# Ordering of the Vector engine's set-up writes at the start of the convolution stage, against the normalisation stage before it

A Trainium2 kernel in raw Bass, reviewed for correctness before it was run.

## The reference

~~~python
import jax, jax.numpy as jnp
from jax import lax
import numpy as np
D_MODEL = 1024
BATCH = 1
SEQ = 1024
DEPTH = 2
N_MIXERS = 2
PLE_DIM = 256
EPS = 1e-6
NEG_BIG = -1e30
A_HEADS = 16
A_KV_HEADS = 4
A_GROUP = A_HEADS // A_KV_HEADS
A_HEAD_DIM = D_MODEL // A_HEADS
A_WIDTH = A_HEADS * A_HEAD_DIM
A_KV_WIDTH = A_KV_HEADS * A_HEAD_DIM
A_IN = A_WIDTH + 2 * A_KV_WIDTH + A_WIDTH
WINDOW = 128
BLOCK = 128
B_HEADS = 16
B_NOPE = 64
B_ROPE = 32
B_VDIM = 64
B_WIDTH = B_HEADS * B_VDIM
Q_LORA = 384
KV_LORA = 256
B_IN = Q_LORA + KV_LORA + B_ROPE + B_WIDTH
ROPE_THETA = 10000.0
Q_BLOCK = 128
N_A = (DEPTH + 1) // 2
N_B = DEPTH // 2
def rms_norm(x, g):
    xf = x.astype(jnp.float32)
    y = xf * lax.rsqrt(jnp.mean(xf * xf, axis=-1, keepdims=True) + EPS)
    return (y * g.astype(jnp.float32)).astype(x.dtype)
def alibi_slopes(n):
    return 2.0 ** (-8.0 * jnp.arange(1, n + 1, dtype=jnp.float32) / n)
def rotate(x, cos, sin):
    half = x.shape[-1] // 2
    x1, x2 = x[..., :half], x[..., half:]
    return jnp.concatenate([x1 * cos - x2 * sin, x1 * sin + x2 * cos], axis=-1)
def windowed_gqa(u, w_in, sink, w_out):
    B_, S, _ = u.shape
    nb = S // BLOCK
    proj = u @ w_in
    q, k, v, z = jnp.split(proj, [A_WIDTH, A_WIDTH + A_KV_WIDTH, A_WIDTH + 2 * A_KV_WIDTH], axis=-1)
    q = q.reshape(B_, nb, BLOCK, A_KV_HEADS, A_GROUP, A_HEAD_DIM).swapaxes(0, 1)
    k = k.reshape(B_, S, A_KV_HEADS, A_HEAD_DIM)
    v = v.reshape(B_, S, A_KV_HEADS, A_HEAD_DIM)
    pad = ((0, 0), (BLOCK, BLOCK), (0, 0), (0, 0))
    kp = jnp.pad(k, pad)
    vp = jnp.pad(v, pad)
    scale = A_HEAD_DIM ** -0.5
    slopes = alibi_slopes(A_HEADS).reshape(A_KV_HEADS, A_GROUP)
    sink_l = sink.astype(jnp.float32).reshape(A_KV_HEADS, A_GROUP)
    qi = jnp.arange(BLOCK)
    kj = jnp.arange(3 * BLOCK)
    rel = (kj[None, :] - BLOCK) - qi[:, None]
    dist = jnp.abs(rel).astype(jnp.float32)
    in_window = jnp.abs(rel) <= WINDOW
    def block_fn(args):
        q_blk, b = args
        start = b * BLOCK
        k_blk = lax.dynamic_slice_in_dim(kp, start, 3 * BLOCK, axis=1)
        v_blk = lax.dynamic_slice_in_dim(vp, start, 3 * BLOCK, axis=1)
        s_pos = start - BLOCK + kj
        valid = in_window & ((s_pos >= 0) & (s_pos < S))[None, :]
        logits = jnp.einsum('bqkgd,bskd->bkgqs', q_blk, k_blk).astype(jnp.float32) * scale
        logits = logits - slopes[:, :, None, None] * dist
        logits = jnp.where(valid, logits, NEG_BIG)
        sink_col = jnp.broadcast_to(sink_l[None, :, :, None, None], logits.shape[:-1] + (1,))
        probs = jax.nn.softmax(jnp.concatenate([logits, sink_col], axis=-1), axis=-1)[..., :-1]
        return jnp.einsum('bkgqs,bskd->bqkgd', probs.astype(v_blk.dtype), v_blk)
    o = lax.map(block_fn, (q, jnp.arange(nb)))
    o = o.swapaxes(0, 1).reshape(B_, S, A_WIDTH)
    return (o * jax.nn.silu(z)) @ w_out
def mla(u, w_in, q_norm, w_qb, kv_norm, w_kvb, w_out):
    B_, S, _ = u.shape
    nb = S // Q_BLOCK
    proj = u @ w_in
    cq, ckv, k_rope, z = jnp.split(proj, [Q_LORA, Q_LORA + KV_LORA, Q_LORA + KV_LORA + B_ROPE], axis=-1)
    q = (rms_norm(cq, q_norm) @ w_qb).reshape(B_, S, B_HEADS, B_NOPE + B_ROPE)
    q_nope, q_rope = q[..., :B_NOPE], q[..., B_NOPE:]
    kv = (rms_norm(ckv, kv_norm) @ w_kvb).reshape(B_, S, B_HEADS, B_NOPE + B_VDIM)
    k_nope, v = kv[..., :B_NOPE], kv[..., B_NOPE:]
    half = B_ROPE // 2
    inv_freq = ROPE_THETA ** (-jnp.arange(half, dtype=jnp.float32) / half)
    ang = jnp.arange(S, dtype=jnp.float32)[:, None] * inv_freq[None, :]
    cos, sin = jnp.cos(ang).astype(u.dtype), jnp.sin(ang).astype(u.dtype)
    q_rope = rotate(q_rope, cos[:, None, :], sin[:, None, :])
    k_rope = rotate(k_rope, cos, sin)
    scale = (B_NOPE + B_ROPE) ** -0.5
    qn = q_nope.reshape(B_, nb, Q_BLOCK, B_HEADS, B_NOPE).swapaxes(0, 1)
    qr = q_rope.reshape(B_, nb, Q_BLOCK, B_HEADS, B_ROPE).swapaxes(0, 1)
    def block_fn(args):
        qn_b, qr_b = args
        logits = (jnp.einsum('bqhd,bshd->bhqs', qn_b, k_nope)
                  + jnp.einsum('bqhr,bsr->bhqs', qr_b, k_rope)).astype(jnp.float32) * scale
        probs = jax.nn.softmax(logits, axis=-1)
        return jnp.einsum('bhqs,bshd->bqhd', probs.astype(v.dtype), v)
    o = lax.map(block_fn, (qn, qr)).swapaxes(0, 1).reshape(B_, S, B_WIDTH)
    return (o * jax.nn.silu(z)) @ w_out
def first_inputs(seed: int = 0) -> dict:
    key = jax.random.key(seed)
    ks = jax.random.split(key, 18)
    f32 = jnp.float32
    nrm = lambda k, shape, s: jax.random.normal(k, shape, f32) * s
    gain = lambda k, shape: 1.0 + 0.05 * jax.random.normal(k, shape, f32)
    return {
        "x": jax.random.normal(ks[0], (BATCH, SEQ, D_MODEL), f32),
        "p": jax.random.normal(ks[1], (DEPTH, BATCH, SEQ, PLE_DIM), f32),
        "norm_g": gain(ks[2], (DEPTH, D_MODEL)),
        "a_w_in": nrm(ks[3], (N_A, D_MODEL, A_IN), D_MODEL ** -0.5),
        "a_sink": nrm(ks[4], (N_A, A_HEADS), 1.0),
        "a_w_out": nrm(ks[5], (N_A, A_WIDTH, D_MODEL), A_WIDTH ** -0.5),
        "b_w_in": nrm(ks[6], (N_B, D_MODEL, B_IN), D_MODEL ** -0.5),
        "b_q_norm": gain(ks[7], (N_B, Q_LORA)),
        "b_w_qb": nrm(ks[8], (N_B, Q_LORA, B_HEADS * (B_NOPE + B_ROPE)), Q_LORA ** -0.5),
        "b_kv_norm": gain(ks[9], (N_B, KV_LORA)),
        "b_w_kvb": nrm(ks[10], (N_B, KV_LORA, B_HEADS * (B_NOPE + B_VDIM)), KV_LORA ** -0.5),
        "b_w_out": nrm(ks[11], (N_B, B_WIDTH, D_MODEL), B_WIDTH ** -0.5),
        "ple_w": nrm(ks[12], (DEPTH, PLE_DIM, D_MODEL), PLE_DIM ** -0.5),
        "ple_norm_g": gain(ks[13], (DEPTH, D_MODEL)),
        "ple_w_gate": nrm(ks[14], (DEPTH, D_MODEL, D_MODEL), D_MODEL ** -0.5),
        "final_norm_g": gain(ks[15], (D_MODEL,)),
    }
def first_block(x, p, norm_g, a_w_in, a_sink, a_w_out, b_w_in, b_q_norm, b_w_qb,
              b_kv_norm, b_w_kvb, b_w_out, ple_w, ple_norm_g, ple_w_gate, final_norm_g):
    h = x
    for i in range(DEPTH):
        u = rms_norm(h, norm_g[i])
        j = i // N_MIXERS
        if i % N_MIXERS == 0:
            y = windowed_gqa(u, a_w_in[j], a_sink[j], a_w_out[j])
        else:
            y = mla(u, b_w_in[j], b_q_norm[j], b_w_qb[j], b_kv_norm[j], b_w_kvb[j], b_w_out[j])
        h = h + y
        gate = jax.nn.sigmoid(rms_norm(h, ple_norm_g[i]) @ ple_w_gate[i])
        h = h + (p[i] @ ple_w[i]) * gate
    return rms_norm(h, final_norm_g)
DEPTH_2 = 1
SSM_HEADDIM = 64
SSM_HEADS = 16
SSM_INNER = SSM_HEADS * SSM_HEADDIM
SSM_GROUPS = 2
SSM_HPG = SSM_HEADS // SSM_GROUPS
SSM_STATE = 64
CONV_K = 4
CHUNK = 128
CONV_DIM = SSM_INNER + 2 * SSM_GROUPS * SSM_STATE
ATT_HEADS = 8
ATT_HEADDIM = 128
ATT_INNER = ATT_HEADS * ATT_HEADDIM
N_BRANCHES = 2
IN_SPLITS = (SSM_INNER, CONV_DIM, SSM_HEADS, ATT_INNER, ATT_INNER, ATT_INNER, ATT_INNER, ATT_HEADS, N_BRANCHES * D_MODEL)
IN_COLS = int(sum(IN_SPLITS))
def _rmsnorm(x, w):
    xf = x.astype(jnp.float32)
    y = xf * lax.rsqrt(jnp.mean(xf * xf, axis=-1, keepdims=True) + EPS)
    return (y * w.astype(jnp.float32)).astype(x.dtype)
def _causal_depthwise_conv(u, w, b):
    ch = u.shape[-1]
    out = lax.conv_general_dilated(
        u, w[:, None, :].astype(u.dtype), window_strides=(1,), padding=[(CONV_K - 1, 0)],
        dimension_numbers=("NWC", "WIO", "NWC"), feature_group_count=ch)
    return out + b.astype(u.dtype)
def _ssd_branch(z, xbc, dt_raw, conv_w, conv_b, dt_bias, a_log, d_skip, ssm_norm_w):
    bsz, s, _ = xbc.shape
    g, r, p, n = SSM_GROUPS, SSM_HPG, SSM_HEADDIM, SSM_STATE
    nc = s // CHUNK
    xbc = jax.nn.silu(_causal_depthwise_conv(xbc, conv_w, conv_b))
    xs, bm, cm = jnp.split(xbc, [SSM_INNER, SSM_INNER + g * n], axis=-1)
    xs = xs.reshape(bsz, s, g, r, p)
    dt = jax.nn.softplus(dt_raw.astype(jnp.float32) + dt_bias.astype(jnp.float32)).reshape(bsz, s, g, r)
    a = dt * (-jnp.exp(a_log.astype(jnp.float32))).reshape(g, r)
    xdt = xs.astype(jnp.float32) * dt[..., None]
    xc = xdt.reshape(bsz, nc, CHUNK, g, r, p)
    bc = bm.astype(jnp.float32).reshape(bsz, nc, CHUNK, g, n)
    cc = cm.astype(jnp.float32).reshape(bsz, nc, CHUNK, g, n)
    ac = a.reshape(bsz, nc, CHUNK, g, r).transpose(0, 3, 4, 1, 2)
    a_cs = jnp.cumsum(ac, axis=-1)
    tril = jnp.tril(jnp.ones((CHUNK, CHUNK), dtype=bool))
    seg = a_cs[..., :, None] - a_cs[..., None, :]
    lmat = jnp.exp(jnp.where(tril, seg, -jnp.inf))
    cb = jnp.einsum("bclgn,bcsgn->bgcls", cc, bc)
    y_diag = jnp.einsum("bgrcls,bcsgrp->bclgrp", cb[:, :, None] * lmat, xc)
    decay_states = jnp.exp(a_cs[..., -1:] - a_cs)
    states = jnp.einsum("bclgn,bgrcl,bclgrp->bcgrpn", bc, decay_states, xc)
    states = jnp.concatenate([jnp.zeros_like(states[:, :1]), states], axis=1)
    cs = jnp.cumsum(jnp.pad(a_cs[..., -1], ((0, 0), (0, 0), (0, 0), (1, 0))), axis=-1)
    tril_c = jnp.tril(jnp.ones((nc + 1, nc + 1), dtype=bool))
    decay_chunk = jnp.exp(jnp.where(tril_c, cs[..., :, None] - cs[..., None, :], -jnp.inf))
    new_states = jnp.einsum("bgrzc,bcgrpn->bzgrpn", decay_chunk, states)
    prev_states = new_states[:, :-1]
    y_off = jnp.einsum("bclgn,bcgrpn,bgrcl->bclgrp", cc, prev_states, jnp.exp(a_cs))
    y = (y_diag + y_off).reshape(bsz, s, g, r, p) + d_skip.astype(jnp.float32).reshape(g, r)[..., None] * xs.astype(jnp.float32)
    y = y.reshape(bsz, s, SSM_INNER).astype(z.dtype)
    return _rmsnorm(y * jax.nn.silu(z), ssm_norm_w)
def _fox_branch(q, k, v, z, f_logit, b_f):
    bsz, s, _ = q.shape
    nb = s // Q_BLOCK
    q = q.reshape(bsz, s, ATT_HEADS, ATT_HEADDIM).transpose(0, 2, 1, 3)
    k = k.reshape(bsz, s, ATT_HEADS, ATT_HEADDIM).transpose(0, 2, 1, 3)
    v = v.reshape(bsz, s, ATT_HEADS, ATT_HEADDIM).transpose(0, 2, 1, 3)
    log_f = jax.nn.log_sigmoid(f_logit.astype(jnp.float32) + b_f.astype(jnp.float32))
    f_cum = jnp.cumsum(log_f, axis=1).transpose(0, 2, 1)
    scale = ATT_HEADDIM ** -0.5
    qb = q.reshape(bsz, ATT_HEADS, nb, Q_BLOCK, ATT_HEADDIM).transpose(2, 0, 1, 3, 4)
    fq = f_cum.reshape(bsz, ATT_HEADS, nb, Q_BLOCK).transpose(2, 0, 1, 3)
    qpos = jnp.arange(s, dtype=jnp.int32).reshape(nb, Q_BLOCK)
    kpos = jnp.arange(s, dtype=jnp.int32)
    def one_block(args):
        qi, fi, pi = args
        logits = jnp.einsum("bhqd,bhkd->bhqk", qi, k).astype(jnp.float32) * scale
        logits = logits + fi[..., :, None] - f_cum[..., None, :]
        logits = jnp.where(pi[:, None] >= kpos[None, :], logits, -jnp.inf)
        probs = jax.nn.softmax(logits, axis=-1).astype(v.dtype)
        return jnp.einsum("bhqk,bhkd->bhqd", probs, v)
    o = lax.map(one_block, (qb, fq, qpos))
    o = o.transpose(1, 0, 3, 2, 4).reshape(bsz, s, ATT_INNER)
    return o * jax.nn.silu(z)
def second_inputs(seed: int = 0) -> dict:
    key = jax.random.key(seed)
    ks = jax.random.split(key, 20)
    d = D_MODEL
    x = jax.random.normal(ks[0], (BATCH, SEQ, d), jnp.float32)
    c = jax.random.normal(ks[1], (BATCH, d), jnp.float32)
    w_ada = jax.random.normal(ks[2], (d, 3 * d), jnp.float32) * d ** -0.5 * 0.5
    b_ada = jax.random.normal(ks[3], (3 * d,), jnp.float32) * 0.01
    norm_w = 1.0 + 0.05 * jax.random.normal(ks[4], (d,), jnp.float32)
    w_in = jax.random.normal(ks[5], (d, IN_COLS), jnp.float32) * d ** -0.5
    conv_w = jax.random.normal(ks[6], (CONV_K, CONV_DIM), jnp.float32) * 0.5
    conv_b = jax.random.normal(ks[7], (CONV_DIM,), jnp.float32) * 0.02
    dt0 = jnp.exp(jax.random.uniform(ks[8], (SSM_HEADS,), jnp.float32, np.log(1e-3), np.log(1e-1)))
    dt_bias = dt0 + jnp.log(-jnp.expm1(-dt0))
    a_log = jnp.log(jax.random.uniform(ks[9], (SSM_HEADS,), jnp.float32, 1.0, 16.0))
    d_skip = 1.0 + 0.1 * jax.random.normal(ks[10], (SSM_HEADS,), jnp.float32)
    ssm_norm_w = 1.0 + 0.05 * jax.random.normal(ks[11], (SSM_INNER,), jnp.float32)
    b_f = jnp.linspace(1.0, 6.0, ATT_HEADS, dtype=jnp.float32) + 0.1 * jax.random.normal(ks[12], (ATT_HEADS,), jnp.float32)
    b_gate = jax.random.normal(ks[13], (N_BRANCHES * d,), jnp.float32) * 0.01
    w_proj_ssm = jax.random.normal(ks[14], (SSM_INNER, d), jnp.float32) * SSM_INNER ** -0.5
    w_proj_att = jax.random.normal(ks[15], (ATT_INNER, d), jnp.float32) * ATT_INNER ** -0.5
    w_out = jax.random.normal(ks[16], (d, d), jnp.float32) * d ** -0.5
    final_norm_w = 1.0 + 0.05 * jax.random.normal(ks[17], (d,), jnp.float32)
    return {"x": x, "c": c, "w_ada": w_ada, "b_ada": b_ada, "norm_w": norm_w, "w_in": w_in,
            "conv_w": conv_w, "conv_b": conv_b, "dt_bias": dt_bias, "a_log": a_log, "d_skip": d_skip,
            "ssm_norm_w": ssm_norm_w, "b_f": b_f, "b_gate": b_gate, "w_proj_ssm": w_proj_ssm,
            "w_proj_att": w_proj_att, "w_out": w_out, "final_norm_w": final_norm_w}
def second_block(x, c, w_ada, b_ada, norm_w, w_in, conv_w, conv_b, dt_bias, a_log, d_skip,
              ssm_norm_w, b_f, b_gate, w_proj_ssm, w_proj_att, w_out, final_norm_w):
    ada = jax.nn.silu(c) @ w_ada + b_ada
    shift, scale, gate = jnp.split(ada, 3, axis=-1)
    offsets = [int(o) for o in np.cumsum(IN_SPLITS)[:-1]]
    for _ in range(DEPTH_2):
        h = _rmsnorm(x, norm_w) * (1.0 + scale[:, None, :]) + shift[:, None, :]
        proj = jnp.einsum("bsd,de->bse", h, w_in)
        z_ssm, xbc, dt_raw, q, k, v, z_att, f_logit, g_logit = jnp.split(proj, offsets, axis=-1)
        y_ssm = _ssd_branch(z_ssm, xbc, dt_raw, conv_w, conv_b, dt_bias, a_log, d_skip, ssm_norm_w)
        y_att = _fox_branch(q, k, v, z_att, f_logit, b_f)
        g_ssm, g_att = jnp.split(jax.nn.sigmoid(g_logit + b_gate), N_BRANCHES, axis=-1)
        merged = g_ssm * jnp.einsum("bse,ed->bsd", y_ssm, w_proj_ssm) + g_att * jnp.einsum("bse,ed->bsd", y_att, w_proj_att)
        x = x + gate[:, None, :] * jnp.einsum("bsd,de->bse", merged, w_out)
    return _rmsnorm(x, final_norm_w)
def setup_inputs(seed=0):
    out = dict(first_inputs(seed))
    for name, value in second_inputs(seed + 1).items():
        if name != "x":
            out[name + "_2"] = value
    return out
def reference(
    x, p, norm_g, a_w_in, a_sink, a_w_out, b_w_in, b_q_norm, b_w_qb, b_kv_norm, b_w_kvb,
    b_w_out, ple_w, ple_norm_g, ple_w_gate, final_norm_g, c_2, w_ada_2, b_ada_2, norm_w_2,
    w_in_2, conv_w_2, conv_b_2, dt_bias_2, a_log_2, d_skip_2, ssm_norm_w_2, b_f_2, b_gate_2,
    w_proj_ssm_2, w_proj_att_2, w_out_2, final_norm_w_2,
):
    x = first_block(
        x, p, norm_g, a_w_in, a_sink, a_w_out, b_w_in, b_q_norm, b_w_qb, b_kv_norm, b_w_kvb,
        b_w_out, ple_w, ple_norm_g, ple_w_gate, final_norm_g,
    )
    return second_block(
        x, c_2, w_ada_2, b_ada_2, norm_w_2, w_in_2, conv_w_2, conv_b_2, dt_bias_2, a_log_2,
        d_skip_2, ssm_norm_w_2, b_f_2, b_gate_2, w_proj_ssm_2, w_proj_att_2, w_out_2,
        final_norm_w_2,
    )
_drawn_inputs = setup_inputs
def setup_inputs(seed=0):
    import zlib
    import numpy as np
    out = dict(_drawn_inputs(seed))
    spreads = {}
    factors = {'norm_g': 4.57,
     'a_sink': 45.376,
     'b_q_norm': 8.0,
     'b_kv_norm': 8.0,
     'ple_norm_g': 4.572,
     'b_ada_2': 7.773,
     'norm_w_2': 4.378,
     'conv_b_2': 25.476,
     'd_skip_2': 38.096,
     'ssm_norm_w_2': 6.324,
     'b_gate_2': 31.485}
    for name, (base, spread) in spreads.items():
        noise = np.random.default_rng([zlib.crc32(name.encode()), seed]).standard_normal(out[name].shape)
        drawn = base * np.exp(spread * noise) if base else spread * noise
        out[name] = __import__('jax').numpy.asarray(drawn.astype(out[name].dtype))
    for name, factor in factors.items():
        out[name] = (out[name] * factor).astype(out[name].dtype)
    return out
~~~

## The kernel before

This version failed with a data race:

~~~text
RaceCondition: Single-core race (core 0)
WRITE(t112_18678) without proper synchronization with prior op READ(t28_76) which is DVE instruction #1909, but this WRITE is only synchronized with DVE instructions through #1892.
Prior Instruction I-17987 : DVE TensorScalarPtr out=[dt.float32@t24_72_set+7168:[[8192, 128], [1, 512]]] in=[dt.float32@t24_72_set+7168:[[8192, 128], [1, 512]], dt.float32@t11_59_set+39:[[175, 128], [1, 1]], dt.float32@t28_76_set:[[1024, 128], [1, 512]]] op0=AluOpType.mult reverse0=False op1=AluOpType.mult reverse1=False apply_transpose=False is_tensor_scalar_addr=False is_scalar_tensor_tensor=True is_tensor_tensor_scan=False negate_second_output=False  update:S[s_x2_out]++1
Current Instruction I-18679 : DVE Memset out=[dt.float32@t112_18678_set:[[1024, 64], [1, 1024]]] mode=Const constant=0 
~~~

Parts that the change does not touch are left out, as marked.

~~~python
from contextlib import ExitStack
import concourse.bass as bass
from concourse import mybir
F32 = mybir.dt.float32
F32R = mybir.dt.float32r
ALU = mybir.AluOpType
ACT = mybir.ActivationFunctionType
AX = mybir.AxisListType.X
P = 128
T = 1024
H = 512
EPS = 1e-6
NEG = -1e30
A_KV = 4
B_HEADS = 16
B_SCALE = 96.0 ** -0.5
C_SCALE = 128.0 ** -0.5
Z_SSM, XBC, DT, Q_ATT, K_ATT, V_ATT, Z_ATT, F_ATT, G_LOG = 0, 1024, 2304, 2320, 3344, 4368, 5392, 6416, 6424
PLE_ORDER = [("gate", 0), ("ple", 0)] + [(nm, n) for n in range(1, 6) for nm in ("ple", "gate")] + [
    ("ple", 6), ("ple", 7), ("gate", 6), ("gate", 7)]
Z_ORDER = [5, 6, 7, 0, 1, 2, 3, 4]
GP_ORDER = [(nm, n) for nm in ("ga", "pa") for n in range(3)] + [(nm, n) for n in range(3, 8) for nm in ("ga", "pa")]
X_ORDER = [0, 1, 2, 3, 8, 9, 4, 5, 6, 7]
def weight_plan():
# ... lines 25 to 70 left out
    W = "w_in_2"
# ... lines 72 to 92 left out
VECS = [("norm_g0", 8), ("norm_g1", 8), ("pn0", 8), ("pn1", 8), ("fng", 8), ("bqn", 3), ("bkn", 2), ("nw2", 8),
        ("ssn", 8), ("fnw2", 8), ("bg", 16), ("cb", 10), ("cw", 40), ("c", 8), ("bada", 24), ("dsk", 8)]
VOFF = {}
# ... lines 96 to 99 left out
NV = _o
class Flow:
# ... lines 102 to 104 left out
    def sem(self, name):
        if name not in self.sems:
            self.sems[name] = self.stack.enter_context(self.nc.semaphore("s_" + name.replace(" ", "_")))
# ... lines 108 to 135 left out
def program(nc, io, table):
    xT, pT, wflat, wada, vecs, rows, cst, abias, tabs, out = io
    stack = ExitStack()
    with stack:
        on = Flow(nc, stack, table)
        pe, dv, ac, po, sp = nc.tensor, nc.vector, nc.scalar, nc.gpsimd, nc.sync
        PLAN = weight_plan()
        NW = len(PLAN)
        WOFF = [0]
        for it in PLAN:
            WOFF.append(WOFF[-1] + P * block_width(it))
        BLK = {}
# ... lines 148 to 150 left out
        BASE = 16512
# ... lines 152 to 172 left out
        ps = stack.enter_context(nc.psum_tensor("ps", [P, 8, H], F32))
        x2d = nc.dram_tensor("x2d", (8, P, T), F32, kind="Internal").ap()
        hd = nc.dram_tensor("hd", (8, P, T), F32, kind="Internal").ap()
        md = nc.dram_tensor("md", (8, P, T), F32, kind="Internal").ap()
# ... lines 177 to 187 left out
        RA = sb([P, T])
        TMPO = cur[0]
# ... lines 190 to 193 left out
        UO = cur[0]
        OO = UO + 65536
        YO = OO + 32768
        Uh, Ul = at(UO, [P, 8, T], F32R), at(UO + 32768, [P, 8, T], F32R)
        OG = at(OO, [P, 8, T])
        hT = at(YO, [P, 8, T])
        U2h, U2l = at(OO, [P, 8, T], F32R), at(YO + 32768, [P, 8, T], F32R)
        RC, RB = at(YO + 65536, [P, T]), at(229344 - 4096, [P, T])
# ... lines 202 to 306 left out
        Y = region(YO)
        Vh, Vl = Y([P, 8, 256], F32R), Y([P, 8, 256], F32R)
        Kh, Kl = Y([P, T], F32R), Y([P, T], F32R)
        QQ = Y([P, 4, T], F32R)
# ... lines 311 to 318 left out
        def stage_a():
            V, Z = BLK["av"], BLK["az"]
# ... lines 321 to 447 left out
        NA = 8 * A_KV
# ... lines 449 to 452 left out
        def stage_attn_a():
            KB, QB = BLK["ak"], BLK["aq"]
# ... lines 455 to 593 left out
            def vector():
# ... lines 595 to 664 left out
                def inverse(i):
                    M = sm[i % 3]
# ... lines 667 to 805 left out
        ALL = ("pe", "dv", "ac", "po")
# ... lines 807 to 809 left out
        def stage_ple(j, st, nxt):
            Ph, Pl = at(UO + 24576, [P, 2, T], F32R), at(UO + 57344, [P, 2, T], F32R)
            praw = [at(UO + 49152 + 4096 * k, [P, T]) for k in range(2)]
            GATE, PLE = BLK["gate"][8 * j:8 * j + 8], BLK["ple"][8 * j:8 * j + 8]
# ... lines 814 to 830 left out
            T_ = tmps(users)
# ... lines 832 to 949 left out
        Y = region(YO)
        CQ = Y([P, 3, T], F32R), Y([P, 3, T], F32R)
        CK = Y([P, 2, T], F32R), Y([P, 2, T], F32R)
# ... lines 953 to 957 left out
        R = region(UO)
        Qs = [(R([P, T], F32R), R([P, T], F32R)) for _ in range(2)]
        VV = R([P, 8, 2, P], F32R)
        PT = [(R([P, 8, 256], F32R), R([P, 8, 256], F32R)) for _ in range(2)]
# ... lines 962 to 979 left out
        def stage_b():
            LQ, LK, LR, Z = BLK["bq"], BLK["bkv"], BLK["brope"][0], BLK["bz"]
# ... lines 982 to 1122 left out
        NI = 8 * B_HEADS
        def stage_attn_b():
            HQ, HK, HV = BLK["hq"], BLK["hk"], BLK["hv"]
            T_ = {}
# ... lines 1127 to 1342 left out
                        .then_inc(*on.up(dv, "q_lo", h, hf))
                    rope_vector(o, qtab[:, half(hf)], T_["a", h, hf][0], T_["b", h, hf][0], [T_["a", h, hf][1], T_["b", h, hf][1]], ("q", h, hf))
                else:
                    src, _ = k_source(h, hf)
                    on.wait_ge(dv, "k_hi", h, hf)
                    dv.tensor_tensor(Ks[h % 2][1][0:64, half(hf)], src, Ks[h % 2][0][0:64, half(hf)], ALU.subtract).then_inc(*on.up(dv, "k_lo", h, hf))
            def gpsimd():
                w_lo(po, HV[0] + 2)
                for s in range(4):
                    head_po(0, s)
                for i in range(NI + 4):
                    if 1 <= i < NI + 1:
                        u, c0 = (i - 1) % 3, 4 * ((i - 1) % 3)
                        on.wait_ge(po, "b inv", i - 1)
                        po.tensor_scalar(Pm[u][:, :], Pm[u][:, :], bm[:, c0 + 2:c0 + 3], 1.0, ALU.mult, ALU.mult).then_inc(*on.up(po, "b probs", i - 1))
                    if i in pair_step and pair_step[i][1] == 1:
                        w_lo(po, HV[pair_step[i][0]] + 2)
                    if i in head_step:
                        head_po(*head_step[i])
                on.ends(po, "end attn B", "po")
            def head_po(h, s):
                hf = s % 2
                if s < 2:
                    if hf:
                        w_lo(po, HQ[h] + 2)
                    for ev in slot_free(h):
                        on.wait_ge(po, *ev)
                    rope_gpsimd(T_["a", h, hf][0], T_["b", h, hf][0], *(t[64:96, half(hf)] for t in Qs[h % 2]), ("q", h, hf))
                elif hf and h % 2 == 0:
                    w_lo(po, HK[h // 2] + 2)
            def sync():
                after(sp, "end B")
                sp.dma_start(qtab[:, :], tabs[1]).then_inc(*on.landed(sp, "tab", 1))
                w_load(HV[0] + 4)
                w_load(HQ[0] + 4)
                w_load(HK[0] + 4)
                for i in range(NI + 4):
                    if i in pair_step and pair_step[i][1] == 1:
                        w_load(HV[pair_step[i][0]] + 4)
                    if i in head_step:
                        h, s = head_step[i]
                        if s == 1:
                            w_load(HQ[h] + 4)
                        elif s == 3 and h % 2 == 0:
                            w_load(HK[h // 2] + 4)
            for e, others in ((dv, ("pe", "ac", "po")), (ac, ("pe", "dv", "po")), (po, ("pe", "dv", "ac"))):
                after(e, "end B", of=others)
            tensor()
            vector()
            scalar()
            gpsimd()
            sync()
        stage_attn_b()
        def stage_split_b():
            order = [(k, hf) for hf in range(2) for k in range(8)]
            def ready(e, k, hf):
                after(e, "end attn B")
                on.wait_ge(e, "b og", 4 * (2 * k + 1) + 2 * hf + 1)
            for k, hf in order:
                ready(ac, k, hf)
                ac.activation(Uh[:, k, half(hf)], OG[:, k, half(hf)], ACT.Copy).then_inc(*on.up(ac, "uh", "P", k, hf))
            for e in (dv, po):
                after(e, "end attn B")
                for k, hf in order:
                    name = low_of(order, k, hf)
                    if e is (dv if name == "ul" else po):
                        on.wait_ge(e, "uh", "P", k, hf)
                        e.tensor_tensor(Ul[:, k, half(hf)], OG[:, k, half(hf)], Uh[:, k, half(hf)], ALU.subtract).then_inc(*on.up(e, name, "P", k, hf))
            on.ends(dv, "end og B", "dv")
            on.ends(ac, "end og B", "ac")
            on.ends(po, "end og B", "po")
            return order
        order_b = stage_split_b()
        stage_out("G1", BLK["bo"], lambda k, hf: [("uh", "P", k, hf), (low_of(order_b, k, hf), "P", k, hf)], "pn1",
                  (lambda k: hd[k], [("end attn B", ALL)], [("hd", 7)]),
                  [("end attn B", ALL), ("end og B", ("dv", "ac", "po"))])
        stage_ple(1, "G1", "D")
        X = region(OO)
        XS = X([P, 8, T])
        BT, CT = X([P, T]), X([P, T])
        XDT = X([P, 8, H])
        BK = X([P, 8, P])
        CB = X([P, 8, P])
        PS = X([P, 8, H])
        MLO = OO + 32768 + 8192 + 16384 + 4096 + 4096 + 16384
        ML = [X([P, T]) for _ in range(2)]
        CP = [X([P, T]), at(YO + 61440, [P, T])]
        xin = [at(MLO, [P, 3 + T]), at(MLO + 4128, [P, 3 + T])]
        rw = X([P, 576])
        s_, e_, d_, q_, sp_ = (X([P, 192]) for _ in range(5))
        AF, tot = rw[:, 384:576], d_
        nacs = X([P, 192])
        dec, etot = X([P, 8, 16]), X([P, 8, 16])
        Z = region(229344 - 4096 - 384)
        noff, pick, SG = Z([P, 8, 8]), Z([64, 24], F32R), at(229344 - 4096, [64, T], F32R)
        every = tuple(range(8))
        need_c = lambda k, hf: [("uh", "C", k, hf), ("ul", "C", k, hf)]
        def stage_norm():
            rows_ = [(k, hf) for hf in range(2) for k in range(8)]
            T_ = tmps([((k, hf), ("ul", "C", k, hf)) for k, hf in rows_])
            for hf in range(2):
                for st, acc in (("D", RB), ("C", RC)):
                    b = bank[st, hf] = next_bank(*every)
                    total(st, hf, b, acc, ("acc", st, 7, hf))
                    freed[b] = [("norm/both", hf)]
            def vector():
                for hf in range(2):
                    rb, rc = RB[:, half(hf)], RC[:, half(hf)]
                    on.wait_ge(dv, "sums/tot", "C", hf)
                    dv.tensor_scalar(rb, ps[:, bank["D", hf], :], EPS, None, ALU.mult).then_inc(*on.up(dv, "norm/first", hf))
                    on.wait_ge(dv, "norm/first", hf)
                    dv.tensor_tensor(rc, ps[:, bank["C", hf], :], rb, ALU.add).then_inc(*on.up(dv, "norm/both", hf))
                for n, (k, hf) in enumerate(rows_):
                    to, before = T_[k, hf]
                    on.wait_ge(dv, "rstd", "C", hf)
                    on.wait_ge(dv, *before)
                    dv.scalar_tensor_tensor(to, hT[:, k, half(hf)], gsc[:, k:k + 1], RC[:, half(hf)], ALU.mult, ALU.mult) \
                        .then_inc(*on.up(dv, "norm/h", k, hf))
                    if n:
                        low_part(*rows_[n - 1])
                low_part(*rows_[-1])
                for k in range(8):
                    for hf in range(2):
                        h = hT[:, k, half(hf)]
                        on.wait_ge(dv, "rstd", "D", hf)
                        dv.scalar_tensor_tensor(h, h, v("fng", k), RB[:, half(hf)], ALU.mult, ALU.mult).then_inc(*on.up(dv, "x2 out", k, hf))
            def low_part(k, hf):
                on.wait_ge(dv, "uh", "C", k, hf)
                dv.scalar_tensor_tensor(Ul[:, k, half(hf)], T_[k, hf][0], ada[:, k:k + 1], Uh[:, k, half(hf)], ALU.add, ALU.subtract) \
                    .then_inc(*on.up(dv, "ul", "C", k, hf))
            def scalar():
                for hf in range(2):
                    on.wait_ge(ac, "norm/both", hf)
                    ac.activation(RC[:, half(hf)], RC[:, half(hf)], ACT.Ln, bias=eps[:, 1:2], scale=1.0 / T).then_inc(*on.up(ac, "ln", "C", hf))
                for hf in range(2):
                    on.wait_ge(ac, "ln", "C", hf)
                    ac.activation(RC[:, half(hf)], RC[:, half(hf)], ACT.Exp, scale=-0.5).then_inc(*on.up(ac, "rstd", "C", hf))
                on.wait_ge(ac, "ada")
                for k, hf in rows_:
                    on.wait_ge(ac, "norm/h", k, hf)
                    on.wait_ge(ac, "end ple", 1, "pe")
                    ac.activation(Uh[:, k, half(hf)], T_[k, hf][0], ACT.Identity, bias=ada[:, k:k + 1]).then_inc(*on.up(ac, "uh", "C", k, hf))
                for hf in range(2):
                    ac.activation(RB[:, half(hf)], RB[:, half(hf)], ACT.Ln, bias=eps[:, 0:1], scale=1.0 / (T * EPS)).then_inc(*on.up(ac, "ln", "D", hf))
                for hf in range(2):
                    on.wait_ge(ac, "ln", "D", hf)
                    ac.activation(RB[:, half(hf)], RB[:, half(hf)], ACT.Exp, scale=-0.5).then_inc(*on.up(ac, "rstd", "D", hf))
            def sync():
                for k in range(8):
                    on.wait_ge(sp, "x2 out", k, 1)
                    sp.dma_start(x2d[k], hT[:, k, :]).then_inc(*on.landed(sp, "x2d", k))
            vector()
            scalar()
            sync()
        stage_norm()
        spv = sp_[:, :].rearrange("p (c h) -> p c h", c=8)
        nv = nacs[:, :].rearrange("p (c h) -> p c h", c=8)
        tv = tot[:, :].rearrange("p (c h) -> p c h", c=8)
        def stage_conv():
            XB, DTF = BLK["xbc"], BLK["dtf"][0]
            T_d = tmps([(hf, ("sums/dt T", 0)) for hf in range(2)])
            def dst(n):
                return XS[:, n, :] if n < 8 else (BT, CT)[n - 8][:, :]
            def tensor():
                for q, n in enumerate(X_ORDER):
                    if n == 2:
                        step_sizes()
                    if n == 4:
                        cumsums()
                    for hf in range(2):
                        bank[XB[q], hf] = lin(XB[q], hf, next_bank(*every), Uh, Ul, need_c, [("conv in", q, hf)])
            def step_sizes():
                for hf in range(2):
                    bank[DTF, hf] = lin(DTF, hf, next_bank(*every), Uh, Ul, need_c, [("dt", hf)])
                b = bank["dt"] = next_bank(*every)
                wait_bank(b)
                for hf in range(2):
                    on.wait_ge(pe, "dt", hf)
                    for c in range(4):
                        t = pe.transpose(ps[:, b, (4 * hf + c) * 24:(4 * hf + c + 1) * 24], T_d[hf][0][0:24, c * P:(c + 1) * P], ident[0:24, 0:24])
                t.then_inc(*on.up(pe, "sums/dt T", 0))
                freed[b] = [("steps/soft", 0)]
            def cumsums():
                b = bank["cum"] = next_bank(*every)
                wait_bank(b)
                on.wait_ge(pe, "steps/decay")
                mm(ps[:, b, 0:192], tri, AF, True, True)
                mm(ps[:, b, 192:384], ones[:, :], AF, True, True).then_inc(*on.up(pe, "sums/cum"))
                freed[b] = [("steps/cum out", 1)]
                for hf in range(2):
                    b = bank["seg", hf] = next_bank(*every)
                    wait_bank(b)
                    for c in range(4):
                        cc = 4 * hf + c
                        t = mm(ps[0:24, b, c * P:(c + 1) * P], AF[:, 24 * cc:24 * cc + 24], tri, True, True)
                    t.then_inc(*on.up(pe, "sums/seg rows", hf))
                    freed[b] = [("steps/seg low", hf)]
            def vector():
                for i in range(2):
                    z = dv.memset(xin[i][:, 0:3], 0.0)
                dv.memset(at(229344 - 4096, [64, T])[:, :], 0.0)
                dv.tensor_tensor(pick[:, :], ident[0:64, 0:24], ident[0:64, 32:56], ALU.add)
                z.then_inc(*on.up(dv, "steps/xin zero"))
                for q, n in enumerate(X_ORDER):
                    if n == 2:
                        softplus()
                    if n == 4:
                        sums()
                    w = VOFF["cw"] + 4 * n
                    for hf in range(2):
                        to, x = dst(n)[:, half(hf)], xin[n % 2]
                        s0 = hf * H
                        if n == 8 and hf == 0:
                            on.wait_ge(dv, "x2d", 7)
                        on.wait_ge(dv, "conv in", q, hf)
                        on.wait_ge(dv, "steps/xin zero")
                        dv.tensor_scalar(to, x[:, s0:s0 + H], vec[:, w:w + 1], v("cb", n), ALU.mult, ALU.add).then_inc(*on.up(dv, "conv", q, hf, 0))
                        for j in (1, 2, 3):
                            on.wait_ge(dv, "conv", q, hf, j - 1)
                            dv.scalar_tensor_tensor(to, x[:, s0 + j:s0 + j + H], vec[:, w + j:w + j + 1], to, ALU.mult, ALU.add) \
                                .then_inc(*on.up(dv, "conv", q, hf, j))
            def softplus():
                n = [0]
                def done(ins):
                    ins.then_inc(*on.up(dv, "steps/soft", n[0]))
                    on.wait_ge(dv, "steps/soft", n[0])
                    n[0] += 1
                S, E, D, Q = s_[:, :], e_[:, :], d_[:, :], q_[:, :]
                on.wait_ge(dv, "sums/dt T", 0)
                on.wait_ge(dv, "rw")
                done(dv.tensor_tensor(S, ps[:, bank["dt"], 0:192], rw[:, 0:192], ALU.add))
                done(dv.tensor_tensor(S, S, rw[:, 192:384], ALU.mult))
                done(dv.tensor_scalar(E, S, -1.0, None, ALU.mult))
                done(dv.tensor_tensor(E, E, S, ALU.min))
                on.wait_ge(dv, "steps_exp/soft", 0)
                done(dv.tensor_scalar(D, E, 2.0, None, ALU.add))
                done(dv.reciprocal(D, D))
                done(dv.tensor_tensor(E, E, D, ALU.mult))
                done(dv.tensor_tensor(D, E, E, ALU.mult))
                done(dv.tensor_scalar(Q, D, 1.0 / 17, None, ALU.mult))
                for m in (15, 13, 11, 9, 7, 5, 3):
                    done(dv.scalar_tensor_tensor(Q, Q, 1.0 / m, D, ALU.add, ALU.mult))
                done(dv.scalar_tensor_tensor(Q, Q, 1.0, E, ALU.add, ALU.mult))
                done(dv.tensor_scalar(S, S, 0.0, None, ALU.max))
                done(dv.scalar_tensor_tensor(sp_[:, :], Q, 2.0, S, ALU.mult, ALU.add))
                on.wait_ge(dv, "steps_exp/soft", 1)
                dv.scalar_tensor_tensor(AF, AF, -1.0, sp_[:, :], ALU.mult, ALU.mult).then_inc(*on.up(dv, "steps/decay"))
            def sums():
                on.wait_ge(dv, "sums/cum")
                dv.tensor_scalar(nacs[:, :], ps[:, bank["cum"], 0:192], -1.0, None, ALU.mult).then_inc(*on.up(dv, "steps/cum out", 0))
                dv.tensor_copy(tot[:, :], ps[:, bank["cum"], 192:384]).then_inc(*on.up(dv, "steps/cum out", 1))
                on.wait_ge(dv, "steps/cum out", 1)
                dv.tensor_tensor(dec[:, :, :], tv[:, :, 0:16], nv[:, :, 0:16], ALU.add).then_inc(*on.up(dv, "steps/cum dec"))
                dv.memset(noff[:, 0, :], 0.0).then_inc(*on.up(dv, "steps/noff", 0))
                for c in range(1, 8):
                    on.wait_ge(dv, "steps/noff", c - 1)
                    dv.tensor_tensor(noff[:, c, :], noff[:, c - 1, :], tv[:, c - 1, 16:24], ALU.subtract).then_inc(*on.up(dv, "steps/noff", c))
                for hf in range(2):
                    on.wait_ge(dv, "steps_exp/seg high", hf)
                    dv.tensor_tensor(SG[32:56, half(hf)], ps[0:24, bank["seg", hf], :], SG[0:24, half(hf)], ALU.subtract).then_inc(*on.up(dv, "steps/seg low", hf))
            def scalar():
                for q, n in enumerate(X_ORDER):
                    if n == 2:
                        for hf in range(2):
                            if hf:
                                w_hi(DTF + 2)
                            to, before = T_d[hf]
                            on.wait_ge(ac, "mm", DTF, hf)
                            on.wait_ge(ac, *before)
                            ac.activation(to[0:24], ps[0:24, bank[DTF, hf], :], ACT.Copy).then_inc(*on.up(ac, "dt", hf))
                        on.wait_ge(ac, "steps/soft", 3)
                        ac.activation(e_[:, :], e_[:, :], ACT.Exp).then_inc(*on.up(ac, "steps_exp/soft", 0))
                        on.wait_ge(ac, "rw")
                        ac.activation(AF, AF, ACT.Exp).then_inc(*on.up(ac, "steps_exp/soft", 1))
                    if n == 4:
                        for hf in range(2):
                            on.wait_ge(ac, "sums/seg rows", hf)
                            on.wait_ge(ac, "steps/xin zero")
                            ac.activation(SG[0:24, half(hf)], ps[0:24, bank["seg", hf], :], ACT.Copy).then_inc(*on.up(ac, "steps_exp/seg high", hf))
                        on.wait_ge(ac, "steps/cum out", 1)
                        ac.activation(etot[:, :, :], tv[:, :, 0:16], ACT.Exp).then_inc(*on.up(ac, "steps_exp/cum", 0))
                        on.wait_ge(ac, "steps/cum dec")
                        ac.activation(dec[:, :, :], dec[:, :, :], ACT.Exp).then_inc(*on.up(ac, "steps_exp/cum", 1))
                    for hf in range(2):
                        if hf:
                            w_hi(XB[q] + 2)
                        on.wait_ge(ac, "mm", XB[q], hf)
                        earlier = [p for p in range(q) if X_ORDER[p] % 2 == n % 2]
                        if earlier:
                            on.wait_ge(ac, "conv", earlier[-1], 1, 3)
                        ac.activation(xin[n % 2][:, 3 + hf * H:3 + hf * H + H], ps[:, bank[XB[q], hf], :], ACT.Copy).then_inc(*on.up(ac, "conv in", q, hf))
                        on.wait_ge(ac, "conv", q, hf, 3)
                        to = dst(n)[:, half(hf)]
                        ac.activation(to, to, ACT.Silu).then_inc(*on.up(ac, "xb", n, hf))
            def gpsimd():
                for q, n in enumerate(X_ORDER):
                    if n == 2:
                        w_lo(po, DTF + 2)
                    w_lo(po, XB[q] + 2)
            def sync():
                for q, n in enumerate(X_ORDER):
                    if n == 2:
                        on.wait_ge(sp, "ul", "C", 7, 1)
                        on.wait_ge(sp, "x2 out", 7, 1)
                        sp.dma_start(rw[:, :], rows[:, 0:576]).then_inc(*on.landed(sp, "rw"))
                        w_load(DTF + 4)
                    w_load(XB[q] + 4)
            tensor()
            vector()
            scalar()
            gpsimd()
            sync()
        stage_conv()
        def stage_ssd():
            ZS = BLK["zs"]
            slots = {3: [(1, 0)], 4: [(1, 1)], 5: [(2, 0)], 6: [(2, 1)], 7: [(3, 0), (3, 1)],
                     11: [(5, 0)], 12: [(5, 1)], 13: [(6, 0)], 14: [(6, 1)], 15: [(7, 0), (7, 1)]}
            users = []
            for g in range(2):
                for c in range(7):
                    users.append((("xd", g, c), ("states", g, c)))
                for hf in range(2):
                    users.append((("z", 4 * g, hf), ("ys", 4 * g, hf)))
                for h in range(8 * g, 8 * g + 8):
                    if h == 9:
                        for hf in range(2):
                            users.append((("sq", 4, hf), ("acc", "S", 4, hf)))
                    for t, hf in slots.get(h, ()):
                        users.append((("z", t, hf), ("ys", t, hf)))
                        users.append((("sq", t, hf), ("acc", "S", t, hf)))
            T_ = tmps(users)
            sbank = {}
            def everything_in(e):
                on.wait_ge(e, "xb", X_ORDER[-1], 1)
                on.wait_ge(e, "steps_exp/cum", 1)
                on.wait_ge(e, "steps/noff", 7)
            def tensor():
                on.wait_ge(pe, "steps_exp/cum", 1)
                on.wait_ge(pe, "steps/seg low", 1)
                for c2 in range(2):
                    b = sbank["bk", c2] = next_bank(0, 1)
                    wait_bank(b)
                    on.wait_ge(pe, "xb", 8, 1)
                    transpose4(ps[:, b, :], BT[:, half(c2)]).then_inc(*on.up(pe, "ssd_T/b", c2))
                    freed[b] = [("bk", c2)]
                for g in range(2):
                    rg = slice(64 * g, 64 * g + 64)
                    for c2 in range(2):
                        b = sbank["cb", g, c2] = next_bank(2, 3)
                        wait_bank(b)
                        on.wait_ge(pe, "xb", 9, 1)
                        for c in range(4):
                            cc = slice((4 * c2 + c) * P, (4 * c2 + c + 1) * P)
                            t = mm(ps[:, b, c * P:(c + 1) * P], BT[rg, cc], CT[rg, cc], True, True)
                        t.then_inc(*on.up(pe, "cb", g, c2))
                        freed[b] = [("cb out", g, c2)]
                    segments(8 * g)
                    for c in range(8):
                        b = sbank["xdt", g, c] = next_bank(0, 1, 2, 3, 6, 7)
                        wait_bank(b)
                        for j in range(4):
                            on.wait_ge(pe, "xb", 4 * g + j, 1)
                        for j in range(4):
                            t = pe.transpose(ps[:, b, j * P:(j + 1) * P], XS[:, 4 * g + j, c * P:(c + 1) * P], ident)
                        t.then_inc(*on.up(pe, "ssd_T/x", g, c))
                        freed[b] = [("xdt", g, c)]
                    gate_pe(4 * g, 0)
                    for c in range(7):
                        b = sbank["states", g, c] = next_bank(0, 1, 2, 3)
                        wait_bank(b)
                        on.wait_ge(pe, "xd", g, c)
                        on.wait_ge(pe, "bk", 1)
                        mm(ps[:, b, :], BK[:, c, :], T_["xd", g, c][0], True, True).then_inc(*on.up(pe, "states", g, c))
                        freed[b] = [("state", g, c, 1)]
                    gate_pe(4 * g, 1)
                    for h in range(8 * g, 8 * g + 8):
                        if h % 8 < 7:
                            segments(h + 1)
                        if h % 2 == 0:
                            earlier_chunks(h // 2)
                        own_chunk(h)
                        for t, hf in slots.get(h, ()):
                            gate_pe(t, hf)
                on.ends(pe, "end ssd", "pe")
            def gate_pe(t, hf):
                bank[ZS[t], hf] = lin(ZS[t], hf, next_bank(6, 7), Uh, Ul, need_c, [("zs_silu", "C", t, hf)])
            def segments(h):
                for hf in range(2):
                    b = 4 + hf
                    wait_bank(b)
                    mm(ps[:, b, :], pick[:, h:h + 1].to_broadcast([64, P]), SG[:, half(hf)], True, True).then_inc(*on.up(pe, "seg", h, hf))
                    freed[b] = [("decay in", h, hf)]
            def earlier_chunks(t):
                g = t // 4
                rg = slice(64 * g, 64 * g + 64)
                cols = slice(P * (t % 4), P * (t % 4) + P)
                on.wait_ge(pe, "state", g, 6, 1)
                for hf in range(2):
                    wait_bank(hf)
                    for c in range(4):
                        cc = 4 * hf + c
# ... lines 1744 to 1897 left out
        Y = region(YO)
        YS = Y([P, 8, T], F32R), Y([P, 8, T], F32R)
        def stage_ssm_out():
            GS, PSM = BLK["gs"], BLK["ps"]
            T_ = tmps([((n, hf), (f"md{(2 * n + hf) % 4}", n, hf)) for n in range(8) for hf in range(2)])
# ... lines 1903 to 1969 left out
        Y = region(YO)
# ... lines 1971 to 1976 left out
        FB = [Y([P, T]), RA]
        fm = Y([P, 16])
        def stage_attn_c():
            FZ, FQ, FK, FV, GA = BLK["fz"], BLK["fq"], BLK["fk"], BLK["fv"], BLK["ga"]
            NF = 64
# ... lines 1982 to 2206 left out
        OS = at(YO, [P, 8, T], F32R), at(YO + 32768, [P, 8, T], F32R)
        def stage_merge():
            GA, PA = BLK["ga"], BLK["pa"]
# ... lines 2210 to 2217 left out
            T_ = tmps(users)
# ... lines 2219 to 2321 left out
        def stage_end():
            CO = BLK["co"]
# ... lines 2324 to 2389 left out
def build(nc, xT, pT, wflat, wada, vecs, rows, cst, abias, tabs, out):
    aps = (xT, pT, wflat, wada, vecs, rows, cst, abias, tabs)
    draft = type(nc)("TRN2", target_bir_lowering=False, num_devices=1)
    io = [draft.dram_tensor(f"in_{n}", a.shape, F32, kind="ExternalInput").ap() for n, a in enumerate(aps)]
    io.append(draft.dram_tensor("out0", out.shape, F32, kind="ExternalOutput").ap())
    program(nc, (*aps, out), program(draft, io, None))
def kernel(**inputs):
# ... lines 2397 to 2421 left out
    r = np.concatenate([np.tile(np.concatenate([f["dt_bias_2"], f["b_f_2"]]), 8), np.tile(sgn, 8),
                        np.tile(np.concatenate([f["a_log_2"], np.zeros(8, np.float32)]), 8), f["a_sink"][0]])
# ... lines 2424 to 2439 left out
    aps = [nc.dram_tensor("in_" + n, a.shape, F32, kind="ExternalInput").ap() for n, a in arrays.items()]
    out = nc.dram_tensor("out0", (T, T), F32, kind="ExternalOutput").ap()
# ... lines 2442 to 2445 left out
~~~

## The change

The convolution stage zeroes the pad columns of `xin` and the 64-row segment buffer `SG`, and builds the selection matrix `pick`, before the convolution loop begins. `SG` takes over the bytes of `RB`, which holds the reciprocal deviation used for the final scaling of the first block's output. The change makes the Vector engine wait for the last `x2 out` instruction before it clears `SG`, so that every read of `RB` has completed by then.

~~~diff
--- before.py
+++ after.py
@@ -1539,8 +1539,9 @@
                     freed[b] = [("steps/seg low", hf)]
             def vector():
                 for i in range(2):
                     z = dv.memset(xin[i][:, 0:3], 0.0)
+                on.wait_ge(dv, "x2 out", 7, 1)
                 dv.memset(at(229344 - 4096, [64, T])[:, :], 0.0)
                 dv.tensor_tensor(pick[:, :], ident[0:64, 0:24], ident[0:64, 32:56], ALU.add)
                 z.then_inc(*on.up(dv, "steps/xin zero"))
                 for q, n in enumerate(X_ORDER):
~~~

## The check

The check is the build for the chip, then a run in the instruction-level simulator with its race detector on. The run must end, and the outputs must be finite and agree with the reference within bounds. The ways it can end:

A. it passes
B. a data race: two accesses to the same memory (SBUF, PSUM or DRAM) that nothing orders, a PSUM bank conflict among them
C. a semaphore race: a wait that different increments can meet, or an increment or clear that is not ordered with a wait and can change what the wait sees
D. deadlock or hang: instructions wait on each other for ever, whether the build finds the cycle, the simulator stops, or the run times out
E. NaN or inf turns up in an output or on the way
F. wrong values: finite, but they differ from the reference by more than the check allows
G. a read of memory that was never written or still holds another tile's data, or an access out of bounds
H. the build refuses the kernel: no space, an operand or instruction that the hardware rules do not allow, or a check of the builder such as low-precision accumulation
I. the chip stops the program with an error

## The review, before the run

**The reported conflict.** `RB` is `at(229344 - 4096, [P, T])`, and the memset covers the same address on partitions 0–63. The last readers of `RB` are the 16 `x2 out` instructions, the final one keyed `(7, 1)`. That is DVE #1909 in the message. The memset was known to follow DVE only through #1892.

Program order alone does not order two accesses on one engine here. The Trainium skill's VectorE page likewise says that the drain between instructions is not a visibility fence. The new `on.wait_ge(dv, "x2 out", 7, 1)` waits for the sixteenth increment of a semaphore that only DVE raises, so all 16 reads are covered.

**Other users of the `RB` bytes.**
- ACT's Ln and Exp on `RB` end in `rstd, "D", hf`, and DVE waits for both halves before `x2 out`.
- PE's `total` reads of `RB` precede `sums/tot, "C", hf`, which DVE also awaits.

**Deadlock.** The awaited increments come from earlier instructions of the same queue, and those depend only on ACT's `rstd`. No new cycle can form. `sync` already uses the same event key.

**`steps` counts.** `z.then_inc(*on.up(dv, "steps/xin zero"))` is still the first `steps` event, attached to the second `xin` memset. The new wait adds no increment, so later values do not move.

**The doubtful signal.** ACT waits for `steps/xin zero` before it writes `SG[0:24]`, yet that signal fires before the `SG` memset. The other wait closes this. `sums/seg rows` comes after PE's wait on `steps/decay`, a DVE instruction later than both the memset and `pick`. The write of `SG[32:56]` follows `steps_exp/seg high`, so it inherits the same chain. PE reads `SG` and `pick` only after `steps/seg low, 1`.

**`xin` memsets ahead of the wait.** `MLO` is OO+81920, inside `U2l` (OO+65536 to OO+98304). DVE reached these memsets through `uh, "C"`, and ACT had waited for `end ple, 1, pe` before that. The previous run passed them.

**Scratch over `RC`.** `RC` is OO+98304 to OO+102400. Most of `d_`, then `q_`, `sp_`, `nacs`, `dec` and `etot`, lie in it. Its last reads are `norm/h`, which come before the awaited `x2 out`. `rw` starts at OO+94208, in old `U2l` bytes, and its DMA waits for `ul, "C", 7, 1`.

**`BT` and `CT` over `hT[0]` and `hT[1]`.** DVE waits for `x2d, 7`, the total of all eight stores, before it writes tile 8. Later writers over the rest of `hT` inherit that through `xb`.

**SSD overlays.** `CP[1]` covers `rw`, `s_`, `e_` and the start of `tot`. `ML` and the first 44 bytes of `CP[0]` cover `xin`. `everything_in` waits for the last `xb`, `steps_exp/cum, 1` and `steps/noff, 7`. ACT's last `xb` also follows `sums/seg rows`, so PE's reads of `AF` are closed.

**PSUM.** The dt, cum and seg banks are freed by `steps/soft, 0`, `steps/cum out, 1` and `steps/seg low`. Each is the last reader of its bank. Column groups that each set the first-matmul flag in one bank are safe, because the flag clears bits and not data (the Trainium skill's PSUM page) and none accumulates further.

**Shapes and initialisation.** Rows 24–31 and 56–63 of `SG` are zeroed. `pick` has ones at rows h and 32+h, so the matmul adds the high and low parts. `noff` and `pick` take 352 of the 384 bytes reserved. The build accepted these operands before.

**Least trust.** The later stages deserve the least. The earlier run stopped at this memset, so it says little about the SSD, the second block's attention and the merge, and much of their code is not shown. A second missing order or a numerical fault there would still appear.

Chances: A 0.70, B 0.14, C 0.02, D 0.03, E 0.02, F 0.06, G 0.02, H 0.005, I 0.005.

Forecast: A

## The result

The version read memory that it had not written, or went out of bounds.

~~~text
RuntimeError: Attempt to read data for sbuf tensor t111_17884 (id: 116) accessed memory that's potentially conflicting with
  - t112_18679 (line 155, 
~~~

## The repair

A later version passed the same check. Against the failing version:

~~~diff
--- before.py
+++ after.py
@@ -1535,19 +1535,19 @@
                     for c in range(4):
                         cc = 4 * hf + c
                         t = mm(ps[0:24, b, c * P:(c + 1) * P], AF[:, 24 * cc:24 * cc + 24], tri, True, True)
                     t.then_inc(*on.up(pe, "sums/seg rows", hf))
                     freed[b] = [("steps/seg low", hf)]
             def vector():
                 for i in range(2):
                     z = dv.memset(xin[i][:, 0:3], 0.0)
                 on.wait_ge(dv, "x2 out", 7, 1)
-                dv.memset(at(229344 - 4096, [64, T])[:, :], 0.0)
+                dv.memset(SG[:, :].bitcast(F32), 0.0)
                 dv.tensor_tensor(pick[:, :], ident[0:64, 0:24], ident[0:64, 32:56], ALU.add)
                 z.then_inc(*on.up(dv, "steps/xin zero"))
                 for q, n in enumerate(X_ORDER):
                     if n == 2:
                         softplus()
                     if n == 4:
                         sums()
                     w = VOFF["cw"] + 4 * n
                     for hf in range(2):
~~~

## Why

**The fault.** The 64-row segment buffer has two tensor handles over the same bytes. One is created with the overlays before `stage_norm`: `SG = ..., at(229344 - 4096, [64, T], F32R)`. The other is created inside the memset itself: `dv.memset(at(229344 - 4096, [64, T])[:, :], 0.0)`. Each `at(...)` gives a tensor of its own. The earlier race message shows this, since it names the memset's output `t112_18678` and `RB`, at the same address, `t28_76`.

In the failing run the two names are `t111_17884` and `t112_18679`. `SG` is the `at` directly before the memset's one in the shown code. Its number, 17884, also lies before I-17987, one of the `x2 out` instructions of `stage_norm`, and `SG` is created before that stage. So t111 is `SG` and t112 is the memset's nameless tensor.

**Order of events.**
1. DVE zeroes all 64 rows through t112. Those bytes now belong to t112.
2. ACT writes `SG[0:24, half(hf)]` through t111.
3. DVE reads `SG[0:24, half(hf)]` and writes `SG[32:56, half(hf)]`, both through t111.
4. In `segments`, PE reads `SG[:, half(hf)]`, all 64 rows, through t111.

Only 24 + 24 = 48 rows were ever written through `SG`. Rows 24–31 and 56–63 hold zeros, but those were written through t112. The simulator refuses a read through t111 of bytes that belong to t112, which is what the message says: reading t111 "accessed memory that's potentially conflicting with" t112.

The matmul needs those 16 rows to be finite. `pick` has zeros there, yet all 64 rows enter the contraction.

**What the change did.** The added wait on `x2 out`, 7, 1 dealt with the reported race, and the run then got past that memset. The two handles were already in the version before, which stopped earlier, at the race.

**The repair.** One line differs: `dv.memset(SG[:, :].bitcast(F32), 0.0)`. The zeros now go through `SG`'s own tensor, so every byte of `SG` that PE reads was written through that handle, and the memset's separate tensor no longer exists. The `bitcast(F32)` keeps the write in float32, as it was, although `SG` is F32R. The address, the partitions and the zeros are unchanged, so the repair corrects the simulator's record of who owns the bytes and not the data. The wait stays and still closes the race. That later version passed the same check.

**Not settled.** The message is cut off after "line 155, ", and it does not print the refused instruction. If ownership is kept byte by byte, the first refused read is the first matmul of `segments`, since the DVE read of rows 0–23 touches bytes already rewritten through `SG`. Coarser bookkeeping might refuse that DVE read first. The helper `at` is left out.

## On a chip

Nothing shown suggests harm on a chip: both handles start at 229344 - 4096, span 64 partitions of T four-byte values, and the memset is ordered before the later uses of `SG`, so the reads would find the zeros. This rests on the code alone and was not run on a chip; the objection is the simulator's, over the ownership of bytes.

## The review in hindsight

The step that went wrong is "Rows 24–31 and 56–63 of `SG` are zeroed." It checked the address and the values, and took a write to the same bytes for a write to `SG`. Through which handle the zeros were written was never asked.

The code and the earlier message had the answer. The memset's target is a fresh `at(229344 - 4096, [64, T])`, not `SG`. The race message gives that target its own name, `t112_18678`, beside `t28_76` for `RB`. Counting the rows written through `SG` itself gives 0–23 and 32–55, while `segments` reads `SG[:, half(hf)]`, all 64 rows. Sixteen rows therefore reach `SG` only through another tensor, which is a case G question.

The review's ordering work on `SG` was sound as far as the runs show: the memset race did not come back. One detail was off: the printed I-17987 writes 512 columns at +7168, which is 7 × 1024, and reads `RB` from its start, so DVE #1909 is the `(7, 0)` instruction and not `(7, 1)`. The wait counts all 16 increments, so it covers both. Its least-trusted place was the later stages. If the refused read is the first matmul of `segments`, the failure did surface there, in `stage_ssd`, but its cause was the memset line the review had just examined. G was given 0.02.

## What to carry to other kernels

When a buffer is cleared through one handle and read through another over the same bytes, check ownership as well as ordering: the simulator can refuse the read even when address, values and order are right. For each read, count the rows written through the very handle that reads them. When a repair cures a race on an instruction, examine that instruction's target again, since the first error may have hidden a second one in the same line. For a zero fill where only the dtype differs, a `bitcast` of the buffer's own handle, as in the passing version, keeps the bytes with that handle; the order of the write against other accesses must still be checked.
